# A change to a kernel

A Trainium2 kernel in raw Bass. Each change is traced through the code before it is run; then its result is given, and at the end why.

## The inputs

From the reference program:

~~~python
D_MODEL = 2048
BATCH = 1
SEQ = 256
DEPTH = 2
CHUNK = 64
GDN_HEADS = 8
GDN_HEAD_DIM = 128
GDN_WIDTH = GDN_HEADS * GDN_HEAD_DIM
GDN_CONV = 4
CONV_WIDTH = 1024
CONV_KERNEL = 31
ATT_HEADS = 8
ATT_KV_HEADS = 2
ATT_HEAD_DIM = 128
ATT_WIDTH = ATT_HEADS * ATT_HEAD_DIM
ATT_KV_WIDTH = ATT_KV_HEADS * ATT_HEAD_DIM
IDX_HEADS = 8
IDX_HEAD_DIM = 64
TOPK_MAX = 256
QBLOCK = 128
REL_BUCKETS = 32
REL_MAX_DIST = 128
N_BRANCH = 3
EPS = 1e-6
IN_SPLITS = (3 * GDN_WIDTH, GDN_WIDTH, GDN_HEADS, GDN_HEADS, 2 * CONV_WIDTH, CONV_WIDTH,
             ATT_WIDTH, ATT_KV_WIDTH, ATT_KV_WIDTH, ATT_WIDTH, IDX_HEADS * IDX_HEAD_DIM,
             IDX_HEAD_DIM, IDX_HEADS, N_BRANCH * D_MODEL)
N_IN = sum(IN_SPLITS)
kernel_name = 'hybrid_gdn_conformer_dsa_trunk'
_drawn_inputs = setup_inputs
def setup_inputs(seed: int = 0) -> dict:
    key = jax.random.key(seed)
    ks = jax.random.split(key, 24)
    d = D_MODEL
    def nrm(k, shape, scale):
        return jax.random.normal(k, shape, jnp.float32) * scale
    return {
        'x': nrm(ks[0], (BATCH, SEQ, d), 1.0),
        'c': nrm(ks[1], (BATCH, d), 1.0),
        'rel_bias': nrm(ks[2], (REL_BUCKETS, ATT_HEADS), 0.5),
        'w_ada': nrm(ks[3], (DEPTH, d, 3 * d), 0.5 * d ** -0.5),
        'b_ada': nrm(ks[4], (DEPTH, 3 * d), 0.02),
        'norm_g': 1.0 + nrm(ks[5], (DEPTH, d), 0.02),
        'w_in': nrm(ks[6], (DEPTH, d, N_IN), d ** -0.5),
        'b_gate': nrm(ks[7], (DEPTH, N_BRANCH * d), 0.02),
        'conv_a_w': nrm(ks[8], (DEPTH, GDN_CONV, 3 * GDN_WIDTH), GDN_CONV ** -0.5),
        'a_log': jnp.log(jax.random.uniform(ks[9], (DEPTH, GDN_HEADS), jnp.float32, 1.0, 16.0)),
        'dt_bias': -4.0 + nrm(ks[10], (DEPTH, GDN_HEADS), 0.5),
        'gdn_norm_g': 1.0 + nrm(ks[11], (DEPTH, GDN_HEAD_DIM), 0.02),
        'w_proj_a': nrm(ks[12], (DEPTH, GDN_WIDTH, d), GDN_WIDTH ** -0.5),
        'conv_b_w': nrm(ks[13], (DEPTH, CONV_KERNEL, CONV_WIDTH), CONV_KERNEL ** -0.5),
        'conv_b_b': nrm(ks[14], (DEPTH, CONV_WIDTH), 0.02),
        'ln_b_g': 1.0 + nrm(ks[15], (DEPTH, CONV_WIDTH), 0.02),
        'ln_b_b': nrm(ks[16], (DEPTH, CONV_WIDTH), 0.02),
        'w_proj_b': nrm(ks[17], (DEPTH, CONV_WIDTH, d), CONV_WIDTH ** -0.5),
        'q_norm_g': 1.0 + nrm(ks[18], (DEPTH, ATT_HEAD_DIM), 0.02),
        'k_norm_g': 1.0 + nrm(ks[19], (DEPTH, ATT_HEAD_DIM), 0.02),
        'w_proj_c': nrm(ks[20], (DEPTH, ATT_WIDTH, d), ATT_WIDTH ** -0.5),
        'w_out': nrm(ks[21], (DEPTH, d, d), d ** -0.5),
    }
def setup_inputs(seed=0):
    import zlib
    import numpy as np
    out = dict(_drawn_inputs(seed))
    spreads = {}
    factors = {'rel_bias': 4.21,
     'b_ada': 3.475,
     'norm_g': 7.317,
     'b_gate': 8.0,
     'gdn_norm_g': 8.0,
     'conv_b_b': 8.0,
     'ln_b_g': 8.0,
     'ln_b_b': 8.0,
     'q_norm_g': 8.0,
     'k_norm_g': 8.0}
    for name, (base, spread) in spreads.items():
        noise = np.random.default_rng([zlib.crc32(name.encode()), seed]).standard_normal(out[name].shape)
        drawn = base * np.exp(spread * noise) if base else spread * noise
        out[name] = jnp.asarray(drawn.astype(out[name].dtype))
    for name, factor in factors.items():
        out[name] = (out[name] * factor).astype(out[name].dtype)
    return out
~~~

## The kernel

This version passes the check below. Parts that the changes do not touch are left out, as marked.

~~~python
from contextlib import ExitStack
import math
import numpy as np
import concourse.bass as bass
from concourse import mybir
F32 = mybir.dt.float32
F32R = mybir.dt.float32r
ALU = mybir.AluOpType
ACT = mybir.ActivationFunctionType
AX = mybir.AxisListType
P = 128
D = 2048
T = 256
DEPTH = 2
KT = D // P
# ... lines 16 to 32 left out
for _n, _s in (("qkv", 3 * CW), ("za", CW), ("beta", HEADS), ("alpha", HEADS), ("glu", 2 * CW), ("zb", CW),
               ("qc", CW), ("kc", 256), ("vc", 256), ("zc", CW), ("qi", IH * IDIM), ("ki", IDIM), ("wi", IH),
               ("gate", 3 * D)):
# ... lines 36 to 40 left out
HK = 2
GW = 512
HC = P * HK * GW
RING = 4
SPLITS = 4 * RING
STAGES = 6
G_IN = KT // HK
G_PR = CT // HK
# ... lines 49 to 57 left out
NP = _at
# ... lines 59 to 96 left out
def trunk(nc, xt, cvec, rel_bias, w_ada, w_in, w_pa, w_pb, w_pc, w_out, b_gate, params, consts, hot, out):
    ctx = ExitStack()
    with ctx:
# ... lines 100 to 102 left out
        raw = sb("raw", 0, [RING, HK, GW])
        wh = sb("wh", 16, [RING, HK, GW], F32R)
        wl = sb("wl", 32, [RING, HK, GW], F32R)
# ... lines 106 to 108 left out
        par = sb("par", 86, [DEPTH, NP])
# ... lines 110 to 116 left out
        cond = tiny("cond", [KT])
# ... lines 118 to 138 left out
        gbias = sb("gbias", 92, [GW])
        gate = sb("gate", 94, [TT, GW])
        merged = sb("merged", 98, [KT, T])
        mtok = sb("mtok", 98, [TT, D])
# ... lines 143 to 193 left out
        xs = sb("xs", 130, [KT, T])
        adaw = [sb(f"adaw{n}", at, [2, 2, GW]) for n, at in enumerate((154, 162, 187, 195))]
        modw = [sb("modw0", 146, [D]), sb("modw1", 162, [D])]
        acc = sb("acc", 170, [2, D])
        rst = sb("rst", 146, [T])
# ... lines 199 to 201 left out
        ps = nc.alloc_psum_tensor("ps", [P, 8, 512], F32)
# ... lines 203 to 207 left out
        def sem(name):
            if name not in sems:
                sems[name] = ctx.enter_context(nc.semaphore(name))
            return sems[name]
        def c_(name, at=0, n=None):
            o, s = CON[name]
            return con[:, o + at:o + at + (n or s)]
        ident, ones = c_("ident"), c_("ones")
        def p_(layer, name, at=0, n=None):
            o, s = PAR[name]
            return par[:, layer, o + at:o + at + (n or s)]
        def spread(ap, at, shape):
            return ap.unsqueeze(at).broadcast_to(shape)
        raw_landed = [sem(f"raw_landed{n}") for n in range(RING)]
        gemm_free = [sem("gemm_free0"), sem("gemm_free1")]
        ada_landed = [sem(f"ada_landed{n}") for n in range(4)]
        mod_landed = [sem(f"mod_landed{n}") for n in range(2)]
        wi = w_in.rearrange("l (k p) n -> l p k n", p=P)
        wa = w_ada.rearrange("l (k p) n -> l p k n", p=P)
        wo = w_out.rearrange("l (k p) n -> l p k n", p=P)
        wp = {"a": w_pa.rearrange("l (k p) n -> l p k n", p=P), "b": w_pb.rearrange("l (k p) n -> l p k n", p=P),
              "c": w_pc.rearrange("l (k p) n -> l p k n", p=P)}
        GATE = {"a": 0, "b": 1, "c": 2}
        SHIFT, SCALE, GATING = 0, 1, 2
        def merged_ps(q):
# ... lines 233 to 238 stand in the diff
        def mod_units(layer):
            first = layer * 3 * KT
            return first, first + KT, first + 2 * KT
        def turn_units(layer, br, last):
            if br == "b":
                part = (layer, GATING, UNIT_A) if not last else (layer + 1, SHIFT, 0)
            elif br == "a":
                part = (layer + 1, SHIFT, UNIT_A) if not last else (layer + 1, SCALE, 0)
            return part if br != "c" and part[0] < DEPTH else None
        CONV_EARLY, CONV_MISC = 23, 16
        MOD_T, MERGED_T = 14, 4
        MERGED_B = (0, 4, 6, 2)
        PREP_K, PREP_QK, INV_T0 = 2, 6, 8
        INV_X = [10, 13, 16, 19, 22]
        INV_Y = [11, 14, 17, 20, 23]
        def halves(ap, level, upper):
            w = 1 << level
            if len(ap.shape) == 2:
                return ap.rearrange("p (g u s) -> p g u s", u=2, s=w)[:, :, upper, :]
            return ap.rearrange("p m (g u s) -> p m g u s", u=2, s=w)[:, :, :, upper, :]
        block = ctx.enter_context(nc.Block())
        @block.sync
        def _(sp):
            sp.dma_start(craw[:], cvec).then_inc(sem("c_landed"), 16)
# ... lines 263 to 280 stand in the diff
                    sp.wait_ge(sem("x_done"), 4 * layer + j + 1)
                    sp.dma_start(dst.rearrange("p (k t) -> p k t", t=T)[:, 4 * j:4 * j + 4], xs[:, 4 * j:4 * j + 4]
                                 ).then_inc(sem(f"stored{j}"), 16)
                for j in range(4):
                    sp.wait_ge(sem(f"stored{j}"), 16 * (layer + 1))
            for layer in range(DEPTH):
                h0 = layer * HCL
                def stream(src, col, k0, hc, slot):
                    if hc >= RING:
                        sp.wait_ge(sem("w_split"), hc - RING + 1)
                    sp.dma_start(raw[:, slot], src[layer, :, k0:k0 + HK, bass.ds(col, GW)]
                                 ).then_inc(raw_landed[slot], 16)
                def group(src, col, hc, n=G_IN, unit=None):
                    for j in range(n):
                        stream(src, col, j * HK, hc + j, j % RING)
                        if unit and j % 4 == 1:
                            unit(j // 4)
                def mod_load(l, part, kt, u, s):
                    sp.wait_ge(sem("mod_used"), u + 1)
                    sp.dma_start(modw[s][:], w_ada[l, bass.ds(kt * P, P), part * D:(part + 1) * D]
                                 ).then_inc(mod_landed[s], 16)
# ... lines 302 to 313 stand in the diff
                    for i in range(2):
                        group(wi, first + i * GW, hc)
                        if i == 0:
                            store(layer - 1)
                        group(wi, second + i * GW, hc + G_IN)
                        hc += 2 * G_IN
                for name, n in (("qc", 2), ("kc", 1), ("qi", 1)):
                    for g in range(n):
                        group(wi, COL[name] + g * GW, hc)
                        hc += G_IN
                        if name == "qc" and g == 0:
                            if layer == 0:
                                sp.wait_ge(sem("ada_used"), 32)
                            sp.dma_start(mraw[:, :, 0:IDIM + HEADS],
                                         wi[layer, :, :, COL["ki"]:COL["ki"] + IDIM + HEADS]
                                         ).then_inc(sem("misc_landed"), 16)
                            sp.dma_start(mraw[:, :, IDIM + HEADS:MISC],
                                         wi[layer, :, :, COL["beta"]:COL["beta"] + 2 * HEADS]
                                         ).then_inc(sem("misc_landed"), 16)
                    if name == "qc":
                        if layer > 0:
                            sp.wait_ge(sem("w_used"), h0 - 4 * G_IN + RING)
                        else:
                            for n in range(STAGES):
                                sp.wait_ge(sem(f"skew{n}"), 16 * len(range(n, HEADS, STAGES)))
                        for qb in range(2):
# ... lines 340 to 343 left out
                            sp.dma_start(dst.rearrange("p (h k) -> p h k", h=HEADS), src
                                         ).then_inc(sem("bias_landed"), 16)
                for name, n in (("qkv", 6), ("zc", 2)):
                    for i in range(n):
                        group(wi, i * GW + COL[name], i * G_IN + hc)
                    hc += n * G_IN
                passes = mod_units(layer)
                for br in "cba":
                    if br == "b":
                        for i in range(2):
                            group(wi, i * GW + COL["zb"], i * G_IN + hc)
                        group(wi, COL["za"], hc + 2 * G_IN)
                        def unit(n):
                            if n == 0:
                                sp.wait_ge(sem("o_sq"), layer + 1)
                                for m in range(2):
                                    mod_load(layer, GATING, m, passes[0] + m, m % 2)
                        group(wi, COL["za"] + GW, hc + 3 * G_IN, unit=unit)
                        hc += 4 * G_IN
                    def turn(i, last):
                        plan = turn_units(layer, br, last) if br != "c" else None
                        unit = unit2 = None
                        if plan:
                            l, part, kt = plan
                            at = passes[(part + 1) % 3] + kt
                            k0 = 0 if last else i * 4
                            def load(n):
                                mod_load(l, part, k0 + (kt + n), k0 + (at + n), n % 2)
# ... lines 372 to 380 left out
                        group(wi, i * GW + (COL["gate"] + GATE[br] * D), i * TURN + hc, unit=unit)
                        sp.wait_ge(sem("gbias_free"), i + (12 * layer + 4 * "cba".index(br) + 1))
                        sp.dma_start(gbias[:], b_gate[layer:layer + 1, bass.ds(i * GW + GATE[br] * D, GW)
                                                      ].broadcast_to([P, GW])).then_inc(sem("gbias_landed"), 16)
                        group(wp[br], i * GW, i * TURN + (hc + G_IN), G_PR, unit=unit2)
# ... lines 386 to 388 left out
                sp.wait_ge(sem("y_split"), 3 * (layer + 1))
                src = xt if layer == 0 else x1
                sp.dma_start(xs[:], src.rearrange("p (k t) -> p k t", t=T)).then_inc(sem("x_landed"), 16)
                for i in range(4):
                    unit = None
                    if layer < DEPTH - 1:
                        def unit(n):
                            for kt in SCALE_AT.get((i, n), ()):
                                mod_load(layer + 1, SCALE, kt, passes[2] + kt, kt % 2)
                    group(wo, i * GW, i * G_IN + hc, unit=unit)
# ... lines 399 to 403 left out
        def _(pool):
            with pool.Fori(0, DEPTH * HCL // SPLITS) as i:
                for n in range(SPLITS):
                    s = n % RING
                    pool.wait_ge(sem("w_rounded"), i * SPLITS + (n + 1))
                    nc.gpsimd.tensor_tensor(wl[:, s], raw[:, s], wh[:, s].bitcast(F32), ALU.subtract
                                            ).then_inc(sem("w_split"), 1)
        @block.scalar
        def _(act):
            A = nc.scalar
            def tanh_half(o, i, b=0.0):
                return A.activation(o, i, ACT.Tanh, bias=b, scale=0.5)
            def pairv(pair):
                return ps[:, 2 * pair:2 * pair + 2, :].rearrange("p b (c t) -> p (b c) t", t=T)
            def rounds(hc, n, s0=0):
                for j in range(n):
                    s = (s0 + j) % RING
                    uses = hc + (j - s)
                    act.wait_ge(raw_landed[s], uses * (16 // RING) + 16)
                    act.wait_ge(sem("w_used"), hc + (j + 1))
                    A.copy(wh[:, s], raw[:, s]).then_inc(sem("w_rounded"), 1)
            def root_mean(layer):
                act.wait_ge(sem("ss_ready"), layer + 1)
                A.activation(rst[:], pb[1][:, 0:T], ACT.Sqrt, bias=epsb[:, 0:1], scale=1.0 / D
# ... lines 428 to 439 stand in the diff
                A.activation(rbb[0:BUCKETS, h % 4], ones[0:BUCKETS, :], ACT.Copy, scale=rbt[0:BUCKETS, h:h + 1]
                             ).then_inc(sem("rbb_ready"), 1)
            for h in range(4):
                bias_row(h)
            for h in range(HEADS):
                act.wait_ge(sem("bias_mm"), h + 1)
                if h + 4 < HEADS:
                    bias_row(h + 4)
                if h >= STAGES:
                    act.wait_ge(sem(f"skew{h % STAGES}"), 16 * (h // STAGES))
# ... lines 450 to 455 stand in the diff
                hc = layer * HCL
                def h_high(q):
                    act.wait_ge(sem("h_ready"), 4 * layer + q + 1)
                    if layer == 0:
                        A.copy(ah[:, 4 * q:4 * q + 4], merged[:, 4 * q:4 * q + 4]).then_inc(sem("hh_ready"), 1)
                        return
                    for kt in range(4 * q, 4 * q + 4):
                        last = A.activation(ah[:, kt], merged[:, kt], ACT.Identity, bias=mods[:, kt:kt + 1])
                    last.then_inc(sem("hh_ready"), 1)
                if layer == 0:
                    for q in range(4):
                        rounds(hc, 2, hc % RING)
                        h_high(q)
                        rounds(hc + 2, 4, (hc + 2) % RING)
                        hc += 6
                    rounds(hc, RING)
                    hc += RING
                    act.wait_ge(sem("w_used"), hc)
                    A.copy(glt[:], pairv(0)).then_inc(gemm_free[0], 1)
                    tanh_half(pairv(1), pairv(1)).then_inc(sem("glt_ready"), 1)
                    rounds(hc, 2)
# ... lines 477 to 482 left out
                else:
                    root_mean(layer)
                    rounds(hc, RING)
                    for q in range(4):
                        h_high(q)
                    hc += RING
# ... lines 489 to 497 left out
                for n, dst in enumerate((qk[:, 0:4], qk[:, 4:8], None, qi[:])):
# ... lines 499 to 506 left out
                    if n < 2:
                        A.activation(sqk[:, 4 * n:4 * n + 4], pairv(n), ACT.Square)
                        A.activation(dst, pairv(n), ACT.Copy, scale=p_(layer, "q_g")).then_inc(gemm_free[n], 1)
                    elif n == 2:
                        kpart = ps[:, 0, :].rearrange("p (c t) -> p c t", t=T)
                        A.activation(sqk[:, 8:10], kpart, ACT.Square).then_inc(sem("sqk_ready"), 1)
# ... lines 513 to 561 left out
                def norm_sq(n):
# ... lines 563 to 565 left out
                    A.activation(nsq[n % 2][:], qkv[:, 4 * n:4 * n + 4], ACT.Square).then_inc(sem("nsq_ready"), 1)
# ... lines 567 to 573 left out
                for n in range(8):
                    if n < 7:
                        rounds(hc, RING)
                        steps[n % 4](n // 4)
                        rounds(hc + RING, RING)
# ... lines 579 to 593 left out
                    hc += 2 * RING
# ... lines 595 to 603 left out
                def gate_tanh(i, n):
# ... lines 605 to 608 left out
                    act.sem_inc(gemm_free[0], 1)
                with act.Fori(0, 4) as i:
# ... lines 611 to 619 left out
                    for lv in range(5):
                        n = INV_X[lv] // HK
# ... lines 622 to 653 left out
                A.activation(osq[:], qg, ACT.Square).then_inc(sem("o_sq"), 1)
# ... lines 655 to 695 left out
                for j in range(4):
# ... lines 697 to 700 left out
                    else:
                        rounds(hc, G_IN if j < 3 else G_IN - RING)
                    hc += G_IN if j < 3 else G_IN - RING
                    if layer < DEPTH - 1 and j > 0:
                        act.wait_ge(sem("x_done"), 4 * layer + j)
                        act.wait_ge(sem("merged_split"), 4 * L1)
                        A.activation(merged[:, 4 * j - 4:4 * j], xs[:, 4 * j - 4:4 * j], ACT.Square
                                     ).then_inc(sem("sq_ready"), 1)
                if layer < DEPTH - 1:
                    for half in range(2):
                        act.wait_ge(sem("x_half"), half + 1)
                        at = 12 + 2 * half
                        A.activation(merged[:, at:at + 2], xs[:, at:at + 2], ACT.Square
                                     ).then_inc(sem("sq_ready"), 1)
                assert hc == L1 * HCL
        @block.tensor
        def _(pe):
# ... lines 718 to 723 left out
            def gemm(hc, gn, pair, act_, n=G_IN, kv=False, before=None, quarter=None, tok=False):
                pe.wait_ge(gemm_free[pair], gn + 1)
                for j in range(n):
# ... lines 727 to 729 left out
                    s = j % RING
                    for k in range(HK):
                        kt = j * HK + k
# ... lines 733 to 735 left out
                        for tt in range(TT if tok else 0):
                            t = slice(tt * P, (tt + 1) * P)
                            mm = three(ps[:, 2 * pair + tt, :], (mv[0][:, t], mv[1][:, t]),
                                       (wh[:, s, k], wl[:, s, k]), kt == n * HK - 1, kt == 0)
                        for ct in range(0 if tok else 4):
                            o = ps[:, 2 * pair + ct // 2, (ct % 2) * T:(ct % 2 + 1) * T]
                            last = kt == n * HK - 1
# ... lines 743 to 750 left out
                    mm.then_inc(sem("w_used"), 1)
            def part_gemm(hc, pair, act_, kt0, kts, n):
                for kt in range(kt0, kt0 + kts):
                    j = hc + (kt - kt0) // HK
                    if kt % HK == 0:
                        pe.wait_ge(sem("w_split"), j + 1)
                    s, k = j % RING, kt % HK
                    for ct in range(4):
                        o = ps[:, 2 * pair + ct // 2, (ct % 2) * T:(ct % 2 + 1) * T]
                        c = slice(ct * P, (ct + 1) * P)
                        mm = three(o, (wh[:, s, k, c], wl[:, s, k, c]), (act_[0][:, kt], act_[1][:, kt]),
                                   kt == n * HK - 1, kt == 0 and ct % 2 == 0)
                    if k == HK - 1:
                        mm.then_inc(sem("w_used"), 1)
            for n in range(RING):
                pe.sem_inc(sem("w_used"), 1)
            for n in range(2):
                pe.sem_inc(gemm_free[n], 1)
            pe.wait_ge(sem("con_landed"), 16)
            def sum_squares(layer, q, half=None):
                pe.wait_ge(sem("sq_ready"), 4 * layer + q + 1 + (half or 0))
                for kt in range(4 * q + 2 * (half or 0), 4 * q + (4 if half is None else 2 * half + 2)):
# ... lines 773 to 780 stand in the diff
                if h >= 4:
# ... lines 782 to 787 stand in the diff
                    for j in range(4 * q, 4 * q + 4):
                        mm = M.matmul(pb[2][:, part * KT + j:part * KT + j + 1], acc[:, part, j * P:(j + 1) * P],
                                      ones[:, 0:1], start=True, stop=True)
                mm.then_inc(sem("ada_turned"), 1)
            def mod_sum(part, half):
                for j in range(KT):
                    mm = M.matmul(pb[0][:, part * KT + j:part * KT + j + 1], acc[:, half, j * P:(j + 1) * P],
                                  ones[:, 0:1], start=True, stop=True)
                mm.then_inc(sem("mod_summed"), 1)
            H = (ah, al)
            Y = (yh, yl)
            for layer in range(DEPTH):
                L1 = layer + 1
                hc = layer * HCL
                gn = [layer * (GROUPS // 2 - 1)] * 2
                def group(pair, act_, n=G_IN, **kw):
                    nonlocal hc
                    gemm(hc, gn[pair], pair, act_, n, **kw)
                    hc += n
                    gn[pair] += 1
                if layer == 0:
                    for n in range(2):
# ... lines 810 to 1020 left out
                def gate_turns(branch, first, n, before=None, before_proj=None):
                    at = hc + first * TURN
                    with pe.Fori(0, n) as i:
                        gemm(i * TURN + at, i + (gn[0] + first), 0, H, tok=True, before=before)
                        pe.wait_ge(sem("y_split"), 3 * layer + branch)
                        gemm(i * TURN + (at + G_IN), i + (gn[1] + first), 1, Y, G_PR, tok=True, before=before_proj)
# ... lines 1027 to 1029 left out
                def shift_sum():
                    pe.wait_ge(sem("mod_used"), 2 + passes[1] + KT)
                    mod_sum(SHIFT, 1)
# ... lines 1033 to 1036 left out
                def turn_merged(q):
# ... lines 1038 to 1042 left out
                    for ct in range(4):
                        for tt in range(TT):
                            at = (ct % 2) * T + tt * P
                            mm = M.transpose(ps[:, MERGED_B[q] + ct // 2, at:at + P],
                                             mtok[:, tt, q * GW + ct * P:q * GW + (ct + 1) * P], ident)
# ... lines 1048 to 1058 left out
                if layer < DEPTH - 1:
                    def scale_side():
                        pe.wait_ge(sem("mod_used"), 2 + passes[2] + SCALE_SIDE + 1)
                    def scale_sum():
                        pe.wait_ge(sem("mod_used"), 2 + passes[2] + KT)
                        mod_sum(SCALE, 0)
                    steps = {4: [scale_side, lambda: sum_squares(L1, 0)], 7: [lambda: sum_squares(L1, 1)],
                             12: [lambda: sum_squares(L1, 2)]}
                group(1, H, before=steps)
                if layer < DEPTH - 1:
                    scale_sum()
                    for half in range(2):
                        sum_squares(L1, 3, half)
                assert hc == L1 * HCL
        @block.vector
        def _(dve):
            V = nc.vector
            def done(s):
                V.drain().then_inc(sem(s), 1)
            def pairv(pair):
                return ps[:, 2 * pair:2 * pair + 2, :].rearrange("p b (c t) -> p (b c) t", t=T)
            V.memset(epsb[:, 0:1], EPS)
            V.memset(epsb[:, 1:2], 4 * EPS)
            V.memset(epsb[:, 2:3], P * EPS)
            done("eps_ready")
            for n in range(2):
                dve.sem_inc(sem("mod_used"), 1)
            for name in ("glt_free", "gate_free", "zt_free", "gbias_free"):
                dve.sem_inc(sem(name), 1)
            dve.wait_ge(sem("cond_tanh"), 1)
            V.scalar_tensor_tensor(cond[:], cond[:], 1.0, craw[:], ALU.add, ALU.mult)
            V.drain()
            V.tensor_scalar(cond[:], cond[:], 0.5, None, ALU.mult)
            def normed_x():
# ... lines 1093 to 1118 stand in the diff
                side = acc[:, which].rearrange("p (b n) -> p b n", b=4)
                wide = ps[:, 4:8, :]
                o = wide if first <= kt < last else side
                w = modw[s][:].rearrange("p (b n) -> p b n", b=4)
                if kt == 0:
                    unit = V.tensor_scalar(o, w, cond[:, 0:1], None, ALU.mult)
                else:
                    unit = V.scalar_tensor_tensor(o, w, cond[:, kt:kt + 1], wide if first < kt <= last else side,
                                                  ALU.mult, ALU.add)
                unit.then_inc(sem("mod_used"), 1)
            def mods_from(layer, part):
                dst = gout[:] if part == GATING else mods[:, part * KT:(part + 1) * KT]
                return V.tensor_tensor(dst, pb[0][:, part * KT:(part + 1) * KT],
                                       p_(layer, "b_ada", part * KT, KT), ALU.add)
            def layer_mods(layer):
                dve.wait_ge(sem("mod_summed"), 3 * layer)
                mods_from(layer, SCALE).then_inc(sem("mods_ready"), 1)
                V.drain()
                V.scalar_tensor_tensor(gsc[:], mods[:, KT:2 * KT], 1.0, p_(layer, "norm_g"), ALU.add, ALU.mult)
                V.drain()
                dve.wait_ge(sem("rms_ready"), layer + 1)
                V.reciprocal(rstp, rst[:])
                V.drain()
            def quarter_mods(q):
                part = slice(4 * q, 4 * q + 4)
                dve.wait_ge(sem("ada_turned"), q + 1)
                for n in (SHIFT, SCALE):
                    at = n * KT + 4 * q
                    last = V.tensor_tensor(mods[:, at:at + 4], pb[2][:, at:at + 4], p_(0, "b_ada", at, 4), ALU.add)
                if q == 3:
                    last.then_inc(sem("mods_ready"), 1)
                V.drain()
                V.scalar_tensor_tensor(gsc[:, part], mods[:, KT + 4 * q:KT + 4 * q + 4], 1.0,
                                       p_(0, "norm_g", 4 * q, 4), ALU.add, ALU.mult)
                V.drain()
            for layer in range(DEPTH):
                L1 = layer + 1
                hc = layer * HCL + RING
                passes = mod_units(layer)
                if layer > 0:
                    layer_mods(layer)
                def h_low(q):
                    dve.wait_ge(sem("hh_ready"), 4 * layer + q + 1)
                    V.tensor_tensor(al[:, 4 * q:4 * q + 4], merged[:, 4 * q:4 * q + 4],
                                    ah[:, 4 * q:4 * q + 4].bitcast(F32), ALU.subtract).then_inc(sem("hT_ready"), 1)
                def shifted_low(q):
                    dve.wait_ge(sem("hh_ready"), 4 * layer + q + 1)
                    for kt in range(4 * q, 4 * q + 4):
                        m = V.scalar_tensor_tensor(al[:, kt], merged[:, kt], mods[:, kt:kt + 1],
                                                   ah[:, kt].bitcast(F32), ALU.add, ALU.subtract)
# ... lines 1169 to 1184 stand in the diff
                        m = V.scalar_tensor_tensor(merged[:, kt], xs[:, kt], gsc[:, kt:kt + 1], rstp, ALU.mult,
                                                   ALU.mult)
                    m.then_inc(sem("h_ready"), 1)
                    V.drain()
                    if q:
                        shifted_low(q - 1)
                if layer > 0:
                    shifted_low(3)
                V.memset(upad[:, :, 0:pad], 0.0)
                def glu(i):
                    dve.wait_ge(sem("glt_ready"), 2 * layer + i + 1)
                    pair = 3 if layer == 0 and i else 1
                    u = V.scalar_tensor_tensor(upad[:, 4 * i:4 * i + 4, pad:], pairv(pair), 1.0, glt[:], ALU.add,
                                               ALU.mult)
                    if pair == 1:
                        u.then_inc(gemm_free[1], 1)
                    done("glt_free")
                def conv_b(half, n0, n1):
                    for n in range(n0, n1):
                        for ct in range(4 * half, 4 * half + 4):
                            o = ps[:, 4 + ct // 2, (ct % 2) * T:(ct % 2 + 1) * T]
# ... lines 1206 to 1209 left out
                            else:
                                V.scalar_tensor_tensor(o, upad[:, ct, back:back + T], w, o, ALU.mult, ALU.add)
                        V.drain()
                def conv_b_out(half):
                    for ct in range(4 * half, 4 * half + 4):
                        V.tensor_scalar(ub[:, ct], ps[:, 4 + ct // 2, (ct % 2) * T:(ct % 2 + 1) * T], 0.5,
                                        p_(layer, "conv_bb", ct, 1), ALU.mult, ALU.add)
# ... lines 1217 to 1234 left out
                V.tensor_tensor(gt1[:], tok[:, :, 2 * HEADS:], spread(p_(layer, "dt"), 1, [P, TT, HEADS]), ALU.add)
# ... lines 1236 to 1248 left out
                V.tensor_scalar(beta[:], gt2[:], 0.5, 0.5, ALU.mult, ALU.add)
                V.tensor_scalar(hbeta[:], gt2[:], 0.25, 0.25, ALU.mult, ALU.add)
                dve.wait_ge(sem("soft_out"), L1)
                V.tensor_tensor(gdec[:], gdec[:], gt1[:], ALU.add)
                V.drain()
                V.scalar_tensor_tensor(gdec[:], gdec[:], -1.0, spread(ea[:], 1, [P, TT, HEADS]), ALU.mult, ALU.mult
                                       ).then_inc(sem("g_ready"), 1)
                def choose(qb):
# ... lines 1257 to 1260 left out
                    for h in range(1, IH):
                        V.drain()
                        V.scalar_tensor_tensor(sc, rl[:, h, 0:keys], tok[:, qb, h:h + 1], sc, ALU.mult, ALU.add)
# ... lines 1264 to 1273 left out
                def soft_max(qb):
# ... lines 1275 to 1279 left out
                    for h in range(HEADS):
                        V.scalar_tensor_tensor(probs[:, h, 0:keys],
                                               pb[h // 2][:, (h % 2) * T:(h % 2) * T + keys],
                                               rq[:, h * TT + qb:h * TT + qb + 1], bs[:, h], ALU.mult, ALU.add)
                    V.drain()
                    pr = probs[:, :, 0:keys]
                    V.tensor_tensor(pr, pr, spread(madd[:, 0:keys], 1, [P, HEADS, keys]), ALU.add)
# ... lines 1287 to 1290 left out
                def normalise(qb):
# ... lines 1292 to 1296 left out
                    V.tensor_tensor(pr, pr, spread(ssum[:], 2, [P, HEADS, keys]), ALU.mult
# ... lines 1298 to 1302 left out
                def conv_a(i):
                    dve.wait_ge(sem("w_used"), hc + (i + 1) * G_IN)
                    wide = pairv(i % 2)
                    for back in range(TAPS_A):
                        for ct in range(4):
                            w = p_(layer, "conv_a", (4 * i + ct) * TAPS_A + TAPS_A - 1 - back, 1)
                            if back == 0:
                                last = V.tensor_scalar(cacc[:, ct], wide[:, ct], w, None, ALU.mult)
                            else:
                                last = V.scalar_tensor_tensor(cacc[:, ct, back:], wide[:, ct, 0:T - back], w,
                                                              cacc[:, ct, back:], ALU.mult, ALU.add)
# ... lines 1314 to 1317 left out
                def silu_a(i):
                    dve.wait_ge(sem("conv_a_tanh"), 6 * layer + i + 1)
                    V.scalar_tensor_tensor(qkv[:, 4 * i:4 * i + 4], ctan[:], 1.0, cacc[:], ALU.add, ALU.mult)
# ... lines 1321 to 1341 left out
                def z_silu(n, half, zbuf):
                    dve.wait_ge(sem("zt_ready"), 6 * layer + n + 1)
                    tanh = ztc if n < 2 else zt
                    V.scalar_tensor_tensor(zbuf[:, 4 * half:4 * half + 4], tanh[:], 1.0, pairv(half), ALU.add,
# ... lines 1346 to 1353 left out
                def gate_add(i, at, n):
                    dve.wait_ge(sem("gbias_landed"), (i + (n + 1)) * 16)
                    dve.wait_ge(sem("w_used"), i * TURN + (at + G_IN))
                    V.tensor_tensor(ps[:, 0:2, :], ps[:, 0:2, :], spread(gbias[:], 1, [P, TT, GW]), ALU.add
                                    ).then_inc(sem("gate_sum"), 1)
                    done("gbias_free")
                def merge(i, at, n, first):
                    dve.wait_ge(sem("gate_ready"), i + (n + 1))
                    dve.wait_ge(sem("w_used"), i * TURN + (at + TURN))
                    dst = mtok[:, :, bass.ds(i * GW, GW)] if first else mtok[:, :, GW * i:GW * (i + 1)]
                    o = ps[:, 2:4, :]
                    if first:
                        V.scalar_tensor_tensor(dst, gate[:], 1.0, o, ALU.add, ALU.mult).then_inc(gemm_free[1], 1)
                    else:
                        V.scalar_tensor_tensor(o, gate[:], 1.0, o, ALU.add, ALU.mult)
                        V.drain()
                        V.tensor_tensor(dst, dst, o, ALU.add).then_inc(gemm_free[1], 1)
                    done("gate_free")
                    dve.sem_inc(sem("merge_done"), 1)
                def prep_inputs(i):
                    V.tensor_copy(gb[:].rearrange("p (a c) t -> p a c t", a=2),
                                  spread(gdec[:, :, bass.ds(i * 2, 2)].rearrange("p c a -> p a c"), 3, [P, 2, TT, P]))
                    V.tensor_copy(kn[:], qkv[:, bass.ds(i * 2 + 8, 2), :])
                    V.tensor_copy(vs[:], qkv[:, bass.ds(i * 2 + 16, 2), :]).then_inc(sem("prep_in"), 1)
                def prep_turn(i, between=None):
                    n1 = i + (4 * layer + 1)
                    def scal(t):
                        return spread(t[:, :, bass.ds(i * 2, 2)].rearrange("p c a -> p a c"), 3, [P, 2, TT, P])
# ... lines 1382 to 1387 left out
                    V.tensor_tensor(nn[:], dd[:], spread(c_("above"), 1, [P, 4, P]), ALU.max)
                    V.tensor_tensor(um[:], dd[:], spread(c_("below"), 1, [P, 4, P]), ALU.min
# ... lines 1390 to 1402 left out
                    V.tensor_tensor(ns[:], nn[:], spread(c_("level", 0, P), 1, [P, 4, P]), ALU.mult
                                    ).then_inc(sem("inv_n"), 1)
                    V.drain()
                    idb = spread(ident, 1, [P, 4, P])
# ... lines 1407 to 1415 left out
                    for lv in range(1, 6):
                        dve.wait_ge(sem("inv_x"), n1 * 5 + (lv - 5))
                        V.tensor_tensor(xm[:], pb[0].rearrange("p (c t) -> p c t", t=P),
                                        spread(c_("level", lv * P, P), 1, [P, 4, P]), ALU.mult
# ... lines 1420 to 1443 left out
                def split_yc(half):
                    dve.wait_ge(sem("yh_ready"), 3 * layer + 1)
                    part = slice(4 * half, 4 * half + 4)
                    s = V.tensor_tensor(yl[:, part], oc[:, part], yh[:, part].bitcast(F32), ALU.subtract)
# ... lines 1448 to 1471 left out
                def scan_s(c):
                    dve.wait_ge(sem("scan_k"), 3 * layer + c + 1)
                    for h in range(HEADS):
# ... lines 1475 to 1477 left out
                        else:
                            last = V.scalar_tensor_tensor(state[:, h], state[:, h], elast[:, h, c:c + 1], dk,
                                                          ALU.mult, ALU.add)
# ... lines 1481 to 1489 left out
                V.tensor_tensor(ub[:, 0:4], ub[:, 0:4], spread(lst[:, 0], 1, [P, 4, T]), ALU.subtract)
                scan_s(0)
                V.tensor_tensor(ub[:, 4:8], ub[:, 4:8], spread(lst[:, 0], 1, [P, 4, T]), ALU.subtract)
# ... lines 1493 to 1507 left out
                for ct in range(CT):
                    V.tensor_scalar(ub[:, ct], ub[:, ct], p_(layer, "ln_b", ct, 1), None, ALU.add)
# ... lines 1510 to 1513 left out
                def gating_units(*n):
                    for m in n:
                        mod_unit(m, passes[0] + m, m % 2, 0, first=0)
# ... lines 1517 to 1523 left out
                V.scalar_tensor_tensor(ub[:], lnt[:], 1.0, ub[:], ALU.add, ALU.mult)
# ... lines 1525 to 1534 left out
                def turn(i, br, n0, last_a=False):
                    plan = turn_units(layer, br, i == 3)
                    if plan:
                        l, part, kt = plan
                        at = passes[(part + 1) % 3] + kt
                        k0 = 0 if i == 3 else i * 4
                    def units(first):
                        for n in range(first, first + 2):
                            if plan:
                                mod_unit(k0 + (kt + n), k0 + (at + n), n % 2, 0 if part == GATING else 1 - part,
                                         first=0 if part == GATING else UNIT_A)
                    units(0)
                    if last_a and layer < DEPTH - 1:
                        dve.wait_ge(sem("mod_summed"), 3 * layer + 2)
                        mods_from(layer + 1, SHIFT).then_inc(sem("shift_taken"), 1)
# ... lines 1550 to 1579 left out
                dve.wait_ge(sem("x_landed"), 16 * (L1 + 1))
                for j in range(4):
# ... lines 1582 to 1586 left out
                    for ct in range(4):
                        n = 4 * j + ct
                        o = ps[:, 2 * (j % 2) + ct // 2, (ct % 2) * T:(ct % 2 + 1) * T]
                        last = V.scalar_tensor_tensor(xs[:, n], o, gout[:, n:n + 1], xs[:, n], ALU.mult, ALU.add)
# ... lines 1591 to 1598 left out
def kernel(x, c, rel_bias, w_ada, b_ada, norm_g, w_in, b_gate, conv_a_w, a_log, dt_bias, gdn_norm_g, w_proj_a,
# ... lines 1600 to 1617 left out
    params = np.zeros((P, DEPTH, NP), np.float32)
    for name, a in packed.items():
        o, s = PAR[name]
        params[:, :, o:o + s] = a.transpose(1, 0, 2)
    xt = np.ascontiguousarray(f(x)[0].T.reshape(KT, P, T).transpose(1, 0, 2).reshape(P, KT * T))
    arrays = {"xt": xt, "cvec": np.ascontiguousarray(f(c)[0].reshape(KT, P).T), "rel_bias": f(rel_bias),
              "w_ada": f(w_ada), "w_in": f(w_in), "w_pa": f(w_proj_a), "w_pb": f(w_proj_b), "w_pc": f(w_proj_c),
              "w_out": f(w_out), "b_gate": f(b_gate), "params": params, "consts": constants(), "hot": bucket_rows()}
# ... lines 1626 to 1631 left out
    return np.ascontiguousarray(yt.reshape(P, KT, T).transpose(2, 1, 0).reshape(1, T, D))
~~~

## The check

Each version is built for the chip and then run in the instruction-level simulator with its race detector on. The run must end, and the outputs must be finite and agree with the reference within bounds. A version can fail by a data race, a semaphore race, a deadlock, NaN or inf, wrong values, a read of memory that it has not written, or a refusal by the build. The simulator fills memory that was never written with NaN and refuses most reads of bytes that still belong to an earlier tile.

## Change 1, to the kernel above

~~~diff
--- before.py
+++ after.py
@@ -233,6 +233,7 @@
             return ps[:, MERGED_B[q]:MERGED_B[q] + 2, :].rearrange("p b (c t) -> p (b c) t", t=T)
         TURN = G_IN + G_PR
         UNIT_A, UNIT_W = 4, 3
+        ADA_SIDE = 3
         SCALE_SIDE = UNIT_A + 3 * UNIT_W - 1
         SCALE_AT = {(0, 1): (4, 5), (1, 0): (6, 7), (1, 1): (8, 9), (2, 0): (10, 11), (2, 1): (12, 13),
                     (3, 0): (14,), (3, 1): (15,)}
@@ -263,18 +264,17 @@
             sp.dma_start(con[:], consts).then_inc(sem("con_landed"), 16)
             sp.dma_start(hotsb[0:BUCKETS, :], hot).then_inc(sem("hot_landed"), 16)
             sp.dma_start(rbt[0:BUCKETS, :], rel_bias).then_inc(sem("rb_landed"), 16)
-            def ada_quarter(q):
-                for j in range(8):
-                    n = 8 * q + j
-                    if n >= 4:
-                        sp.wait_ge(sem("ada_used"), n - 3)
-                    for part in (SHIFT, SCALE):
-                        col = part * D + q * GW
-                        sp.dma_start(adaw[j % 4][:, :, part], wa[0, :, 2 * j:2 * j + 2, col:col + GW]
-                                     ).then_inc(ada_landed[j % 4], 16)
-                    if n == 3:
-                        sp.dma_start(xs[:], xt.rearrange("p (k t) -> p k t", t=T)).then_inc(sem("x_landed"), 16)
-                        sp.dma_start(par[:], params).then_inc(sem("par_landed"), 16)
+            def ada_load(n):
+                q, j = n // 8, n % 8
+                if n >= 4:
+                    sp.wait_ge(sem("ada_used"), n - 3)
+                for part in (SHIFT, SCALE):
+                    col = part * D + q * GW
+                    sp.dma_start(adaw[j % 4][:, :, part], wa[0, :, 2 * j:2 * j + 2, col:col + GW]
+                                 ).then_inc(ada_landed[j % 4], 16)
+                if n == 2:
+                    sp.dma_start(xs[:], xt.rearrange("p (k t) -> p k t", t=T)).then_inc(sem("x_landed"), 16)
+                    sp.dma_start(par[:], params).then_inc(sem("par_landed"), 16)
             def store(layer):
                 dst = out if layer == DEPTH - 1 else x1
                 for j in range(4):
@@ -302,12 +302,18 @@
                 hc = h0
                 first, second = COL["glu"], COL["glu"] + CW
                 if layer == 0:
-                    for q in range(4):
-                        ada_quarter(q)
-                        for col in (first, second, first + GW):
-                            for j in range(2 * q, 2 * q + 2):
-                                stream(wi, col, j * HK, hc, hc % RING)
-                                hc += 1
+                    chunks = [(col, j) for q in range(4) for col in (first, second, first + GW)
+                              for j in range(2 * q, 2 * q + 2)]
+                    def chunk(n):
+                        col, j = chunks[n]
+                        stream(wi, col, j * HK, n, n % RING)
+                    for n in range(32):
+                        ada_load(n)
+                        q, i = (n - 3) // 8, (n - 3) % 8
+                        if n >= 3 and i < 6:
+                            chunk(6 * q + i)
+                    chunk(23)
+                    hc += 24
                     group(wi, second + GW, hc)
                     hc += G_IN
                 else:
@@ -428,12 +434,6 @@
                              ).then_inc(sem("rms_ready"), 1)
             act.wait_ge(sem("c_landed"), 16)
             tanh_half(cond[:], craw[:]).then_inc(sem("cond_tanh"), 1)
-            act.wait_ge(sem("x_landed"), 16)
-            act.wait_ge(sem("eps_ready"), 1)
-            for q in range(4):
-                A.activation(merged[:, 4 * q:4 * q + 4], xs[:, 4 * q:4 * q + 4], ACT.Square
-                             ).then_inc(sem("sq_ready"), 1)
-            root_mean(0)
             act.wait_ge(sem("rb_landed"), 16)
             act.wait_ge(sem("con_landed"), 16)
             def bias_row(h):
@@ -450,6 +450,12 @@
                 A.copy(stage[:, h % STAGES, :], ps[:, h % 4, :]).then_inc(sem("bias_row"), 1)
                 act.wait_ge(sem("bias_row"), h + 1)
                 act.dma_start(skew[h], stage[:, h % STAGES, :]).then_inc(sem(f"skew{h % STAGES}"), 16)
+            act.wait_ge(sem("x_landed"), 16)
+            act.wait_ge(sem("eps_ready"), 1)
+            for q in range(4):
+                A.activation(merged[:, 4 * q:4 * q + 4], xs[:, 4 * q:4 * q + 4], ACT.Square
+                             ).then_inc(sem("sq_ready"), 1)
+            root_mean(0)
             act.sem_inc(sem("prep_wT"), 1)
             for layer in range(DEPTH):
                 L1 = layer + 1
@@ -773,8 +779,6 @@
                     mm = M.matmul(pb[1][:, 0:T], ones, merged[:, kt], start=kt == 0, stop=kt == KT - 1)
                 if kt == KT - 1:
                     mm.then_inc(sem("ss_ready"), 1)
-            for q in range(4):
-                sum_squares(0, q)
             pe.wait_ge(sem("hot_landed"), 16)
             for h in range(HEADS):
                 pe.wait_ge(sem("rbb_ready"), h + 1)
@@ -782,6 +786,8 @@
                     pe.wait_ge(sem("bias_row"), h - 3)
                 M.matmul(ps[:, h % 4, :], rbb[0:BUCKETS, h % 4], hotsb[0:BUCKETS, :], start=True, stop=True
                          ).then_inc(sem("bias_mm"), 1)
+            for q in range(4):
+                sum_squares(0, q)
             def ada_sum(q):
                 pe.wait_ge(sem("ada_summed"), q + 1)
                 for part in (SHIFT, SCALE):
@@ -1093,26 +1099,29 @@
                 dve.wait_ge(sem("rms_ready"), 1)
                 V.reciprocal(rst[:], rst[:])
                 V.drain()
-                for q in range(4):
-                    V.tensor_tensor(merged[:, 4 * q:4 * q + 4], xs[:, 4 * q:4 * q + 4],
-                                    spread(rst[:], 1, [P, 4, T]), ALU.mult)
-            def ada_part(q):
+            def normed_quarter(q):
+                V.tensor_tensor(merged[:, 4 * q:4 * q + 4], xs[:, 4 * q:4 * q + 4],
+                                spread(rst[:], 1, [P, 4, T]), ALU.mult)
+            def ada_part(q, k0, k1):
                 wide, side = ps[:, 6:8, :], acc[:, :, q * GW:(q + 1) * GW]
                 V.drain()
-                for kt in range(KT):
+                for kt in range(k0, k1):
                     j, m = kt // 2, kt % 2
                     if m == 0:
                         dve.wait_ge(ada_landed[j % 4], 32 * ((8 * q + j) // 4 + 1))
                     w = adaw[j % 4][:, m]
-                    o = wide if kt < KT - 1 else side
+                    ahead = ADA_SIDE if q else 0
+                    o = wide if ahead <= kt < KT - 1 else side
                     if kt == 0:
                         u = V.tensor_scalar(o, w, cond[:, kt:kt + 1], None, ALU.mult)
                     else:
-                        u = V.scalar_tensor_tensor(o, w, cond[:, kt:kt + 1], wide, ALU.mult, ALU.add)
+                        u = V.scalar_tensor_tensor(o, w, cond[:, kt:kt + 1], wide if kt > ahead else side,
+                                                   ALU.mult, ALU.add)
                     if m:
                         u.then_inc(sem("ada_used"), 1)
                     V.drain()
-                dve.sem_inc(sem("ada_summed"), 1)
+                if k1 == KT:
+                    dve.sem_inc(sem("ada_summed"), 1)
             def mod_unit(kt, u, s, which, last=KT - 1, first=UNIT_A):
                 V.drain()
                 dve.wait_ge(mod_landed[s], (u - s) * 8 + 16)
@@ -1169,16 +1178,23 @@
                     m.then_inc(sem("hT_ready"), 1)
                 for q in range(4):
                     if layer == 0:
-                        ada_part(q)
                         if q == 0:
+                            ada_part(0, 0, 10)
                             normed_x()
+                        normed_quarter(q)
+                        ada_part(q, ADA_SIDE + 2 if q else 10, KT)
+                        if q == 0:
                             dve.wait_ge(sem("par_landed"), 16)
                             dve.wait_ge(sem("con_landed"), 16)
+                        if q < 3:
+                            ada_part(q + 1, 0, ADA_SIDE)
                         quarter_mods(q)
                         for kt in range(4 * q, 4 * q + 4):
                             m = V.tensor_scalar(merged[:, kt], merged[:, kt], gsc[:, kt:kt + 1], mods[:, kt:kt + 1],
                                                 ALU.mult, ALU.add)
                         m.then_inc(sem("h_ready"), 1)
+                        if q < 3:
+                            ada_part(q + 1, ADA_SIDE, ADA_SIDE + 2)
                         h_low(q)
                         continue
                     for kt in range(4 * q, 4 * q + 4):
~~~

### Trace

1. Hunks in order.
 - Constant `ADA_SIDE = 3` is added.
 - SP: `ada_quarter(q)` becomes `ada_load(n)`; the loads of `xs` and `par` move from n == 3 to n == 2.
 - SP, layer 0: weight chunks 0 to 23 are interleaved with the 32 ada loads (`raw`, `w_split`, `ada_used`).
 - ACT: the squares into `merged` and `root_mean(0)` move behind the bias rows.
 - PE: `sum_squares(0, q)` moves behind the bias matmuls.
 - DVE: `normed_x` is cut into quarters; `ada_part` takes a kt range and starts quarters 1 to 3 in `acc`; the layer 0 loop runs part of quarter q+1 around `quarter_mods(q)`.

2. Chunk schedule. `chunks` holds 4 × 6 = 24 entries in the old order, and the slot is n % RING with hc = n, as before. n=3 gives (q,i)=(0,0), chunk 0; n=8 gives chunk 5; n=9 and 10 give none; n=11 gives chunk 6; n=16 chunk 11; n=19 to 24 chunks 12 to 17; n=27 to 31 chunks 18 to 22; then `chunk(23)` and `hc += 24`. Each chunk is sent once and in order, so `raw_landed[slot]` counts hold.

3. Ada semaphores. Load n adds 32 to slot n % 4 (j % 4 equals n % 4), and the wait is `32 * ((8 * q + j) // 4 + 1)`: n=0 waits 32, n=10 waits 96, n=31 waits 256. Reuse waits for `ada_used` n-3, meaning load n-4 is consumed. Ranges 0–3, 3–5, 5–16 split pairs: kt 2 waits, kt 3 increments without waiting, but kt 2 waited earlier on the same engine. Kt 4 waits, kt 5 increments. Eight increments per quarter, 32 in all, as `sp.wait_ge(sem("ada_used"), 32)` needs.

4. Does the early part deadlock? The first four ada loads and chunk 0 have no waits, and x is sent at n=2. ACT's bias rows need PE's `bias_mm`, PE needs `rbb_ready` and `bias_row`; neither needs the squares now. Then ACT squares, PE sums, ACT gives `rms_ready`. DVE runs `ada_part(0, 0, 10)` on loads 0 to 4; load 4 needs `ada_used` 1. At n=7 chunk 4 needs `w_split` 1: ACT rounds chunks 0 and 1 after `root_mean(0)`, with the four initial `w_used`. Up to `root_mean(0)`, ACT and PE wait on DVE for nothing beyond `eps_ready`, which is set before.

5. The turn from quarter 0 to 1. Load 9 waits `ada_used` 6 and load 10 waits 7, both from `ada_part(0, 10, KT)` on loads 5 to 7, already sent. At n=11 chunk 6 waits `w_split` 3, chunk 2, which ACT rounds only after `h_high(0)` and `h_ready` 1. DVE reaches that after `ada_part(1, 0, 3)`, needing loads 8 and 9, both ahead of chunk 6 on SP. `ada_part(1, 3, 5)` needs load 10, also sent by then. `h_low(0)` waits `hh_ready` 1, given by ACT's `h_high(0)`. So `hT_ready` comes without load 11.

6. Middle of quarter 1. At n=13 load 13 waits `ada_used` 10 (kt 5, load 10). Chunk 8 waits `w_split` 5, and rounding chunk 4 needs `w_used` 5, hence the matmul of chunk 0, which needs `h_low(0)`; that is done. Chunk 11 needs chunk 7 split, so chunk 3 used: quarter 0 again. At n=19 chunk 12 waits chunk 8, behind `h_high(1)`; loads 16, 17, 18 stand before it. The PE loop order for layer 0 is left out; with `ada_sum(q)` before the gemms of q and those before `ada_sum(q+1)`, no cycle forms.

7. Last quarter. At n=27 chunk 18 waits chunk 14, behind `h_high(2)`; loads 24 to 26 precede it. Load 31 waits `ada_used` 28, load 27, and stands before chunk 22, which needs only chunk 18 split, so chunk 14 used. Chunk 23 needs chunk 19, then chunk 15. These belong to quarter 2's gemms. The queue drains.

8. Accumulator paths. For q=0, ahead=0: kt 0 writes wide, 1 to 14 read and write wide, 15 writes side. For q=2, ahead=3: kt 0 writes side, kt 1 and 2 read and write side, kt 3 reads side into wide, kt 4 to 14 stay in wide, kt 15 goes to side. Each term counts once and no unwritten bytes are read. All operands are [P, 2, 512] with at most one PSUM input; the SBUF pair starts at partition 0 in both, as the Trainium skill advises for VectorE. Each kt ends in `V.drain()`.

9. PSUM banks: wide is banks 6 and 7. The definition of `pb` is left out; its use beside pairs 0 and 1 points to banks 4 to 7, putting `pb[2]` in bank 6. Does `ada_sum(q)` collide with the early part of q+1? Between `ada_summed` and the `ada_turned` wait DVE runs only kt 0 to 2, which touch SBUF alone. Bank 6 is written again at kt 3, after `quarter_mods(q)` waited on `ada_turned`, read its columns and drained. The Trainium skill makes two engines on one bank a collision, and this order avoids it. `ada_sum(q)` reads columns q*GW of `acc`, while DVE writes (q+1)*GW: disjoint.

10. `ada_part(0, 0, 10)` now runs beside the bias work in banks 0 to 3 and `sum_squares` in `pb[1]`, bank 5 on the same reading. The old code also let DVE's ada work run beside those. No shared bank is seen. Gemms on banks 0 to 5 come only after `hT_ready`, behind `rms_ready` and the bias copies in ACT order.

11. Moved reads and writes of `merged`, `xs`, `rst`. Squares are all summed by `ss_ready`, then `rms_ready`, then `normed_quarter(0)`. Quarter q is rewritten only after `h_low(q-1)`, on columns nobody else holds. Its result is drained at the head of `ada_part`. `xs` is read as late as `normed_quarter(3)`: the SP load into `mraw`, whose address is left out, waits `ada_used` 32, behind that read. `rst` shares 146 with `modw0`, whose loads wait for `o_sq`. The `stage` and `rbb` rows ran beside writes of `merged` before, so an overlap there is improbable. `par_landed` is waited before `quarter_mods(0)`.

12. Weighing. No count, slot, bank or order fault was found. The riskiest new access is kt 3 of the next quarter writing bank 6 after PE used it; `dve.wait_ge(sem("ada_turned"), q + 1)` in `quarter_mods` closes it. The remaining doubt is the hidden PE loop. The forecast is a pass.

Verdict before the run: it passes the check (chance of passing: 88 in 100).

### Result

The version passed the check.

## Why change 1 passed

A near version failed with a data race:

~~~text
PsumBankConflict: PSUM bank conflict (core 0): DVE WRITE(ps) and the earlier PE WRITE(ps) both use PSUM bank 6, partitions 0-31, and nothing orders them: the earlier instruction is PE instruction #32 and engine DVE is only synchronized with PE instructions through #24.
Prior Instruction I-4182 :  PE Matmult out=[dt.float32@ps_set+3091:[[4096, 128], [1, 1]]] in=[dt.float32@con_54_set+128:[[1536, 128], [1, 1]], dt.float32@acc_141_set+2432:[[4096, 128], [1, 128]]] start_tensor_calc=True stop_tensor_calc=True tile_size=(128, 128) tile_position=(0, 0)  update:S[ada_turned]++1
[cut]
~~~

From that version to this one:

~~~diff
--- before.py
+++ after.py
@@ -234,4 +234,5 @@
         TURN = G_IN + G_PR
         UNIT_A, UNIT_W = 4, 3
+        ADA_SIDE = 3
         SCALE_SIDE = UNIT_A + 3 * UNIT_W - 1
         SCALE_AT = {(0, 1): (4, 5), (1, 0): (6, 7), (1, 1): (8, 9), (2, 0): (10, 11), (2, 1): (12, 13),
@@ -1110,9 +1111,11 @@
                         dve.wait_ge(ada_landed[j % 4], 32 * ((8 * q + j) // 4 + 1))
                     w = adaw[j % 4][:, m]
-                    o = wide if kt < KT - 1 else side
+                    ahead = ADA_SIDE if q else 0
+                    o = wide if ahead <= kt < KT - 1 else side
                     if kt == 0:
                         u = V.tensor_scalar(o, w, cond[:, kt:kt + 1], None, ALU.mult)
                     else:
-                        u = V.scalar_tensor_tensor(o, w, cond[:, kt:kt + 1], wide, ALU.mult, ALU.add)
+                        u = V.scalar_tensor_tensor(o, w, cond[:, kt:kt + 1], wide if kt > ahead else side,
+                                                   ALU.mult, ALU.add)
                     if m:
                         u.then_inc(sem("ada_used"), 1)
@@ -1180,10 +1183,10 @@
                             normed_x()
                         normed_quarter(q)
-                        ada_part(q, 5 if q else 10, KT)
+                        ada_part(q, ADA_SIDE + 2 if q else 10, KT)
                         if q == 0:
                             dve.wait_ge(sem("par_landed"), 16)
                             dve.wait_ge(sem("con_landed"), 16)
                         if q < 3:
-                            ada_part(q + 1, 0, 3)
+                            ada_part(q + 1, 0, ADA_SIDE)
                         quarter_mods(q)
                         for kt in range(4 * q, 4 * q + 4):
@@ -1192,5 +1195,5 @@
                         m.then_inc(sem("h_ready"), 1)
                         if q < 3:
-                            ada_part(q + 1, 3, 5)
+                            ada_part(q + 1, ADA_SIDE, ADA_SIDE + 2)
                         h_low(q)
                         continue
~~~

The change lets DVE begin quarter q+1 of the modulation sum before quarter q's column sums have been handed over. PE's `ada_sum(q)` writes those columns in PSUM bank 6, and `wide = ps[:, 6:8, :]` covers bank 6 too. DVE is ordered behind PE only by `dve.wait_ge(sem("ada_turned"), q + 1)` in `quarter_mods(q)`, and `ada_part(q + 1, 0, ADA_SIDE)` runs before that wait.

In the passing version `ahead = ADA_SIDE if q else 0` sends kt 0, 1 and 2 of quarters 1 to 3 to `side`, a slice of `acc` in SBUF. Bank 6 is first written again at kt 3, in `ada_part(q + 1, ADA_SIDE, ADA_SIDE + 2)`, after the wait.

The near version split the ranges the same way (0 to 3, then 3 to 5) but kept `o = wide if kt < KT - 1 else side`, so kt 0 wrote bank 6 with nothing ordering it. Its message names that pair: a DVE write to `ps` and a PE matmul updating `ada_turned`, bank 6. In the kernel before the change the whole of the next `ada_part` followed `quarter_mods(q)`.

The rule, that unordered engines may not share a bank and quadrant, stands in the message and in the Trainium skill's PSUM page.

The trace in hindsight. The forecast was right. Step 9 decided it: kt 0 to 2 "touch SBUF alone" and kt 3 follows the wait. It inferred `pb[2]` in bank 6 from use, its definition being left out; the near version's message confirms bank 6. Step 8's side and wide paths recount correctly. One detail is false: step 6 ties `ada_used` 10 to kt 5 and load 10, but quarter 0 gives eight increments, so the tenth comes from kt 3 of quarter 1, which ends load 9, as step 3's own rule says. The increment comes earlier than step 6 has it, so its conclusion stands. Steps 6 and 7 rest on the left-out PE loop for layer 0, as step 6 says; the run ending settles that no cycle forms. Step 10 also rests on the inferred `pb` banks, and step 11's "improbable" on `stage` and `rbb` overlapping `merged` was a guess; the race detector's pass settles both for the simulator. On a chip: not run.

To carry over. When an accumulation is started earlier, ahead of the wait that hands over another engine's result, list the PSUM banks of each early write and check that none is a bank the other engine may still be writing.
